# Router logits widened to two blocks, new PE filler matmuls, and a later place for the first expert's gated-bias sums and the last expert's combines

A Trainium2 kernel in raw Bass, reviewed for correctness before it was run.

## The reference

~~~python
import jax, jax.numpy as jnp
from jax import lax
import numpy as np
D_MODEL = 1024
BATCH = 1
SEQ = 256
DEPTH = 1
DEC_BATCH = 8
DEC_SEQ = 8
PAST_LEN = 2048
PAGE_SIZE = 128
LRU_WIDTH = D_MODEL
LRU_HEADS = 16
LRU_BLOCK = LRU_WIDTH // LRU_HEADS
LRU_C = 8.0
CONV_A_WIDTH = 4
SC_WIDTH = D_MODEL
CONV_B_WIDTH = 3
IN_WIDTH = 2 * LRU_WIDTH + 3 * SC_WIDTH + 2 * D_MODEL
N_EXPERTS = 32
TOP_K = 4
D_FF = D_MODEL
SWIGLU_LIMIT = 7.0
SWIGLU_ALPHA = 1.702
MOE_BLOCK = 128
LN_EPS = 1e-5
DEEPNORM_ALPHA = (2.0 * DEPTH) ** 0.25
DEEPNORM_BETA = (8.0 * DEPTH) ** -0.25
kernel_name = "hawk_shortconv_moe_deepnorm_step"
def layernorm(x, g, b):
    xf = x.astype(jnp.float32)
    mu = jnp.mean(xf, axis=-1, keepdims=True)
    var = jnp.mean(jnp.square(xf - mu), axis=-1, keepdims=True)
    y = (xf - mu) * lax.rsqrt(var + LN_EPS) * g.astype(jnp.float32) + b.astype(jnp.float32)
    return y.astype(x.dtype)
def causal_dwconv(x, buf, w):
    width = w.shape[0]
    s = x.shape[1]
    xp = jnp.concatenate([buf.astype(x.dtype), x], axis=1)
    y = xp[:, 0:s] * w[0]
    for k in range(1, width):
        y = y + xp[:, k:k + s] * w[k]
    return y, xp[:, -(width - 1):]
def rglru(x, wa, ba, wx, bx, lam, h0):
    bsz, s, _ = x.shape
    xb = x.reshape(bsz, s, LRU_HEADS, LRU_BLOCK)
    r = jax.nn.sigmoid((jnp.einsum("bshi,hij->bshj", xb, wa).reshape(bsz, s, LRU_WIDTH) + ba).astype(jnp.float32))
    i = jax.nn.sigmoid((jnp.einsum("bshi,hij->bshj", xb, wx).reshape(bsz, s, LRU_WIDTH) + bx).astype(jnp.float32))
    log_a = -LRU_C * r * jax.nn.softplus(-lam.astype(jnp.float32))
    a = jnp.exp(log_a)
    b = jnp.sqrt(-jnp.expm1(2.0 * log_a)) * (i * x.astype(jnp.float32))
    b = b.at[:, 0].add(a[:, 0] * h0.astype(jnp.float32))
    def combine(left, right):
        a_l, b_l = left
        a_r, b_r = right
        return a_l * a_r, a_r * b_l + b_r
    _, h = lax.associative_scan(combine, (a, b), axis=1)
    return h.astype(x.dtype), h[:, -1].astype(x.dtype)
def moe_ffn(x, router_w, router_b, w_gu, b_gu, w_down, b_down):
    bsz, s, d = x.shape
    t = bsz * s
    x2 = x.reshape(t, d)
    logits = x2.astype(jnp.float32) @ router_w.astype(jnp.float32) + router_b.astype(jnp.float32)
    top_vals, top_idx = lax.top_k(logits, TOP_K)
    gates = jax.nn.softmax(top_vals, axis=-1).astype(x.dtype)
    n_assign = t * TOP_K
    flat_e = top_idx.reshape(n_assign).astype(jnp.int32)
    flat_tok = jnp.repeat(jnp.arange(t, dtype=jnp.int32), TOP_K)
    flat_w = gates.reshape(n_assign)
    order = jnp.argsort(flat_e)
    sorted_e = flat_e[order]
    counts = jnp.zeros((N_EXPERTS,), jnp.int32).at[flat_e].add(1)
    padded = (counts + MOE_BLOCK - 1) // MOE_BLOCK * MOE_BLOCK
    start = jnp.cumsum(counts) - counts
    end_pad = jnp.cumsum(padded)
    start_pad = end_pad - padded
    dest = start_pad[sorted_e] + jnp.arange(n_assign, dtype=jnp.int32) - start[sorted_e]
    n_blocks = -(-n_assign // MOE_BLOCK) + N_EXPERTS
    n_rows = n_blocks * MOE_BLOCK
    row_tok = jnp.full((n_rows,), t, jnp.int32).at[dest].set(flat_tok[order])
    row_w = jnp.zeros((n_rows,), x.dtype).at[dest].set(flat_w[order])
    block_e = jnp.minimum(
        jnp.searchsorted(end_pad, jnp.arange(n_blocks, dtype=jnp.int32) * MOE_BLOCK, side="right"),
        N_EXPERTS - 1)
    x_rows = jnp.concatenate([x2, jnp.zeros((1, d), x.dtype)], axis=0)[row_tok]
    x_rows = x_rows.reshape(n_blocks, MOE_BLOCK, d)
    def expert_block(args):
        xb, e = args
        gu = xb @ w_gu[e] + b_gu[e]
        gate = jnp.minimum(gu[:, :D_FF], SWIGLU_LIMIT)
        up = jnp.clip(gu[:, D_FF:], -SWIGLU_LIMIT, SWIGLU_LIMIT)
        h = (up + 1.0) * (gate * jax.nn.sigmoid(SWIGLU_ALPHA * gate))
        return h @ w_down[e] + b_down[e]
    y_rows = lax.map(expert_block, (x_rows, block_e)).reshape(n_rows, d)
    y = jax.ops.segment_sum(y_rows * row_w[:, None], row_tok, num_segments=t + 1)[:t]
    return y.reshape(bsz, s, d)
def hybrid_layer(x, h0, conv_a_buf, sc_buf, w_in, b_in, conv_a_w, conv_a_b, lru_wa, lru_ba, lru_wx, lru_bx,
                 lru_lambda, conv_b_w, w_out, ln1_g, ln1_b, router_w, router_b, w_gu, b_gu, w_down, b_down,
                 ln2_g, ln2_b):
    proj = x @ w_in + b_in
    splits = [LRU_WIDTH, 2 * LRU_WIDTH, 2 * LRU_WIDTH + SC_WIDTH, 2 * LRU_WIDTH + 2 * SC_WIDTH,
              2 * LRU_WIDTH + 3 * SC_WIDTH, 2 * LRU_WIDTH + 3 * SC_WIDTH + D_MODEL]
    xa, ga, b_gate, c_gate, v_sc, m_a, m_b = jnp.split(proj, splits, axis=-1)
    xa_c, conv_a_new = causal_dwconv(xa, conv_a_buf, conv_a_w)
    h, h_last = rglru(xa_c + conv_a_b, lru_wa, lru_ba, lru_wx, lru_bx, lru_lambda, h0)
    y_a = h * jax.nn.gelu(ga)
    u_c, sc_new = causal_dwconv(c_gate * v_sc, sc_buf, conv_b_w)
    y_b = b_gate * u_c
    mixed = (jax.nn.sigmoid(m_a) * y_a + jax.nn.sigmoid(m_b) * y_b) @ w_out
    x = layernorm(DEEPNORM_ALPHA * x + mixed, ln1_g, ln1_b)
    x = layernorm(DEEPNORM_ALPHA * x + moe_ffn(x, router_w, router_b, w_gu, b_gu, w_down, b_down), ln2_g, ln2_b)
    return x, h_last, conv_a_new, sc_new
def setup_inputs(seed: int = 0) -> dict:
    key = jax.random.key(seed)
    ks = jax.random.split(key, 26)
    nrm = lambda k, shape, scale: scale * jax.random.normal(k, shape, jnp.float32)
    u = jax.random.uniform(ks[9], (DEPTH, LRU_WIDTH), jnp.float32, 0.9, 0.999)
    a0 = u ** (1.0 / LRU_C)
    lru_lambda = jnp.log(a0) - jnp.log1p(-a0)
    return {
        "x_prompt": nrm(ks[0], (BATCH, SEQ, D_MODEL), 1.0),
        "x_sample": nrm(ks[1], (DEC_BATCH, DEC_SEQ, D_MODEL), 1.0),
        "state_rglru_h": nrm(ks[2], (DEPTH, DEC_BATCH, LRU_WIDTH), 0.5),
        "state_rglru_conv": nrm(ks[3], (DEPTH, DEC_BATCH, CONV_A_WIDTH - 1, LRU_WIDTH), 1.0),
        "state_shortconv": nrm(ks[4], (DEPTH, DEC_BATCH, CONV_B_WIDTH - 1, SC_WIDTH), 1.0),
        "w_in": nrm(ks[5], (DEPTH, D_MODEL, IN_WIDTH), D_MODEL ** -0.5),
        "b_in": nrm(ks[6], (DEPTH, IN_WIDTH), 0.02),
        "conv_a_w": nrm(ks[7], (DEPTH, CONV_A_WIDTH, LRU_WIDTH), CONV_A_WIDTH ** -0.5),
        "conv_a_b": nrm(ks[8], (DEPTH, LRU_WIDTH), 0.02),
        "lru_wa": nrm(ks[10], (DEPTH, LRU_HEADS, LRU_BLOCK, LRU_BLOCK), LRU_BLOCK ** -0.5),
        "lru_ba": nrm(ks[11], (DEPTH, LRU_WIDTH), 0.02),
        "lru_wx": nrm(ks[12], (DEPTH, LRU_HEADS, LRU_BLOCK, LRU_BLOCK), LRU_BLOCK ** -0.5),
        "lru_bx": nrm(ks[13], (DEPTH, LRU_WIDTH), 0.02),
        "lru_lambda": lru_lambda,
        "conv_b_w": nrm(ks[14], (DEPTH, CONV_B_WIDTH, SC_WIDTH), CONV_B_WIDTH ** -0.5),
        "w_out": nrm(ks[15], (DEPTH, D_MODEL, D_MODEL), DEEPNORM_BETA * D_MODEL ** -0.5),
        "ln1_g": 1.0 + nrm(ks[16], (DEPTH, D_MODEL), 0.02),
        "ln1_b": nrm(ks[17], (DEPTH, D_MODEL), 0.02),
        "router_w": nrm(ks[18], (DEPTH, D_MODEL, N_EXPERTS), D_MODEL ** -0.5),
        "router_b": nrm(ks[19], (DEPTH, N_EXPERTS), 0.01),
        "w_gu": nrm(ks[20], (DEPTH, N_EXPERTS, D_MODEL, 2 * D_FF), D_MODEL ** -0.5),
        "b_gu": nrm(ks[21], (DEPTH, N_EXPERTS, 2 * D_FF), 0.02),
        "w_down": nrm(ks[22], (DEPTH, N_EXPERTS, D_FF, D_MODEL), DEEPNORM_BETA * D_FF ** -0.5),
        "b_down": nrm(ks[23], (DEPTH, N_EXPERTS, D_MODEL), 0.02),
        "ln2_g": 1.0 + nrm(ks[24], (DEPTH, D_MODEL), 0.02),
        "ln2_b": nrm(ks[25], (DEPTH, D_MODEL), 0.02),
    }
def reference(x_prompt, x_sample, state_rglru_h, state_rglru_conv, state_shortconv, w_in, b_in, conv_a_w,
              conv_a_b, lru_wa, lru_ba, lru_wx, lru_bx, lru_lambda, conv_b_w, w_out, ln1_g, ln1_b, router_w,
              router_b, w_gu, b_gu, w_down, b_down, ln2_g, ln2_b):
    xp, xs = x_prompt, x_sample
    bp = x_prompt.shape[0]
    hp_l, cp_l, sp_l, hs_l, cs_l, ss_l = [], [], [], [], [], []
    for l in range(DEPTH):
        params = (w_in[l], b_in[l], conv_a_w[l], conv_a_b[l], lru_wa[l], lru_ba[l], lru_wx[l], lru_bx[l],
                  lru_lambda[l], conv_b_w[l], w_out[l], ln1_g[l], ln1_b[l], router_w[l], router_b[l],
                  w_gu[l], b_gu[l], w_down[l], b_down[l], ln2_g[l], ln2_b[l])
        h0 = jnp.zeros((bp, LRU_WIDTH), xp.dtype)
        ca0 = jnp.zeros((bp, CONV_A_WIDTH - 1, LRU_WIDTH), xp.dtype)
        cb0 = jnp.zeros((bp, CONV_B_WIDTH - 1, SC_WIDTH), xp.dtype)
        xp, hp, cp, sp = hybrid_layer(xp, h0, ca0, cb0, *params)
        xs, hs, cs, ss = hybrid_layer(xs, state_rglru_h[l], state_rglru_conv[l], state_shortconv[l], *params)
        hp_l.append(hp); cp_l.append(cp); sp_l.append(sp)
        hs_l.append(hs); cs_l.append(cs); ss_l.append(ss)
    return (xp, xs, jnp.stack(hp_l), jnp.stack(cp_l), jnp.stack(sp_l), jnp.stack(hs_l), jnp.stack(cs_l),
            jnp.stack(ss_l))
_drawn_inputs = setup_inputs
def setup_inputs(seed=0):
    import zlib
    import numpy as np
    out = dict(_drawn_inputs(seed))
    spreads = {}
    factors = {'lru_ba': 8.0,
     'lru_bx': 7.129,
     'router_b': 3.084,
     'b_gu': 8.0,
     'b_down': 6.379,
     'ln2_g': 2.85,
     'ln2_b': 2.807}
    for name, (base, spread) in spreads.items():
        noise = np.random.default_rng([zlib.crc32(name.encode()), seed]).standard_normal(out[name].shape)
        drawn = base * np.exp(spread * noise) if base else spread * noise
        out[name] = __import__('jax').numpy.asarray(drawn.astype(out[name].dtype))
    for name, factor in factors.items():
        out[name] = (out[name] * factor).astype(out[name].dtype)
    return out
~~~

## The kernel before

This version passed the check below.

Parts that the change does not touch are left out, as marked.

~~~python
from contextlib import ExitStack
import concourse.bass as bass
from concourse import mybir
P = 128
D = 1024
KC = D // P
SEQ, DB, DS = 256, 8, 8
NS = DB * DS
T = SEQ + NS
TILES = [(0, P), (P, P), (2 * P, NS)]
IN_W = 7 * D
NP = 7 * KC
RING = 4
PB = 4
SLOTS, UNITS = 10, 6
WIDE = 4 * D
LOOP = 14
ALONE = (0, LOOP, LOOP + 2)
AHEAD = 3
NE, TOPK, FF = 32, 4, 1024
ROWS = 64
MAX_EXTRA = T * TOPK // ROWS
NB = (T + ROWS - 1) // ROWS
HALF = 512
ALPHA = 2.0 ** 0.25
EPS = 1e-5
LIMIT, SW_ALPHA = 7.0, 1.702
XA, GA, BG, CG, V, MA, MB = range(7)
ORDER = [XA, CG, V, GA, BG, MA, MB]
CAW, CAB, LBA, LBX, LAM, CBW, BIN = 0, 32, 40, 48, 56, 64, 88
NPRM = BIN + 7 * KC
ALU = mybir.AluOpType
ACT = mybir.ActivationFunctionType
AX_X = mybir.AxisListType.X
# ... lines 35 to 39 left out
XB, TB, CB = 2, 3, (4, 6, 4)
NEXT_LAST = ((1, 6), (0, 4), (2, 2))
LAST_SUMS = ((1, 6), (0, 4), (2, 0))
T_ORDER = (2, 0, 1)
XT_BANK = {2: 5, 0: 0, 1: 2}
LG_BANK = {2: 4, 0: 5, 1: 0}
PREV, LIST = LOOP - 1, 24
LOWEST, HIGHEST = -3.0e38, 3.0e38
# ... lines 48 to 54 left out
def hybrid_layer(nc, x_prompt, x_sample, state_h, state_conv, state_sc, w_in, b_in, conv_a_w,
# ... lines 56 to 60 left out
    with ctx:
        def sb(name, shape, dt=F32):
            return ctx.enter_context(nc.sbuf_tensor(name, shape, dt))
        def sem(name):
            return ctx.enter_context(nc.semaphore(name))
        base = -(-nc.sbuf_base // 32) * 32
        size = (nc.sbuf_usable_end - base) // 32 * 32
        ctx.enter_context(nc.sbuf_tensor("arena", [P, size // 4], F32))
        slot = 4 * WIDE
        XT, X1 = SLOTS * slot, SLOTS * slot + 12 * D
        MID = X1 + 12 * D
        MID_SIZE = 10 * D
        at = [MID + MID_SIZE]
        def place(name, shape, offset, dt=F32):
            return nc.alloc_sbuf_tensor_at(name, shape, dt, offset=base + offset)
        def small_tile(name, shape, dt=F32):
# ... lines 77 to 101 left out
        so = in_dsm(KC * 54).rearrange("p (c r) -> p c r", c=KC)
        x_tok = place("x_tok", [P, 3, D], XT)
        x1 = place("x1", [P, 3, D], X1)
        y_acc = x_tok
        wab = x1[:, 0:2, :].rearrange("p a (c n) -> p a c n", c=KC)
        st_rows = x1[:, 2, :]
        x_hi = place("x_hi", [P, KC, T], 6 * slot, F32R)
        x_lo = place("x_lo", [P, KC, T], 6 * slot + 10 * D, F32R)
        ln_b = place("ln_b", [P, D], 7 * slot)[:, :]
        ln_g = place("ln_g", [P, D], 7 * slot + 4 * D)[:, :]
        mixT = place("mixT", [P, KC, T], MID)
        xT = place("xT", [P, KC, T], MID)
        so_rows = x_tok[0:54, 0, :]
        bias4 = small_tile("bias4", [P, 3, HALF], F32R)
        onehot = small_tile("onehot", [P, 3, ROWS])
        posT4 = small_tile("posT4", [P, T], F32R)
        ident = small_tile("ident", [P, P])
        onehotT = small_tile("onehotT", [P, 2, T], F32R)
        upper = place("upper", [P, P], at[0] - 8 * T)
        ones = place("ones", [P, P], at[0] - 8 * T + 4 * P)
        rb = place("rb", [P, NE], at[0] - 8 * T + 8 * P)
        upper_r = place("upper_r", [P, P], at[0] - 8 * T + 8 * P + 4 * NE, F32R)
        ones_r = place("ones_r", [P, P], at[0] - 8 * T + 12 * P + 4 * NE, F32R)
        iota = small_tile("iota", [P, ROWS])[:, :]
        rw = small_tile("rw", [P, KC, NE])
        esel4 = place("esel4", [P, 2, 2, ROWS], at[0] - 4 * KC * NE, F32R)
        posm = small_tile("posm", [P, 3, NE])
        gate = small_tile("gate", [P, 3, NE])
        where4 = small_tile("where4", [P, 2, NE])
        row_at = small_tile("row_at", [P, NB + 1])
        shift = small_tile("shift", [P, NB + 1])[:, :]
        items = small_tile("items", [1, 2, LIST], I32)
        pairs = small_tile("pairs", [1, 4], I32)
        stat = small_tile("stat", [P, 3, 2, 6])
        mv = small_tile("mv", [P, 3, 8])
        small = small_tile("small", [P, 8])
        row_no = small_tile("row_no", [P, 1])
        print('ARENA',size,at[0])
        PS = ctx.enter_context(nc.psum_tensor("PS", [P, 8, HALF], F32))
        tiles = place("tiles", [P, 12 * T + 2 * P], 5 * slot)
        bgt, cgt, vt, gel, tma, tmb, xc, tr, ti, rr, aa, sq = (tiles[:, i * T:(i + 1) * T] for i in range(12))
        wcur = tiles[:, 12 * T:12 * T + 2 * P].rearrange("p (a n) -> p a n", a=2)
        hh = vt
        uc = cgt
        xa_p, xa_s = xa_pad[:, 0:259], xa_pad[:, 259:347].rearrange("p (b s) -> p b s", b=DB)
        cv_p, cv_s = cv_pad[:, 0:258], cv_pad[:, 258:338].rearrange("p (b s) -> p b s", b=DB)
        def halves(ap):
            return ap.rearrange("p (a n) -> p a n", a=2)
        def pr(t):
            return t[:, 0:SEQ]
        def sm(t):
            return t[:, SEQ:T].rearrange("p (b s) -> p b s", b=DB)
        mid = place("mid", [P, MID_SIZE // 4], MID)
        xg_sb, xgT_f = (mid[:, i * HALF:(i + 1) * HALF] for i in range(2))
        ys = place("ys", [P, 2, HALF], MID + 8 * HALF, F32R)
        def y_rows(a, low):
            first = ROWS * (a ^ low)
            return ys[first:first + ROWS, a, :]
        th = mid[:, 4 * HALF:5 * HALF]
        hT_f = th
        gT_hi = place("gT_hi", [P, T], MID + 8 * HALF, F32R)
        gT_lo = place("gT_lo", [P, T], MID + 8 * HALF + 4 * T, F32R)
        gate4 = mid[:, 4 * HALF - 3 * P:4 * HALF].rearrange("p (t h e) -> p t h e", t=3, h=4)
        xgT = xgT_f.rearrange("p (j a r) -> p j a r", j=4, a=2)
# ... lines 166 to 188 left out
        x_in = sem("x_in")
        prm_in, st_in, wab_in, misc_in, ln_in = (sem(n) for n in
                                                 ("prm_in", "st_in", "wab_in", "misc_in", "ln_in"))
        raw_in = [sem(f"raw_in{j}") for j in range(RING)]
        hi_ok, lo_ok = sem("hi_ok"), sem("lo_ok")
        wout_in = [sem(f"wout_in{j}") for j in range(4)]
        bias_in, bias_hi, bias_ok = sem("bias_in"), sem("bias_hi"), sem("bias_ok")
        ln2_in = sem("ln2_in")
        last_in = [sem(f"last_in{h}") for h in range(4)]
# ... lines 198 to 201 left out
        gates_done, gates_taken = sem("gates_done"), sem("gates_taken")
        wcur_ok = sem("wcur_ok")
        prm_ok = sem("prm_ok")
        xa_free, cv_free, xc_ok, block_ok = sem("xa_free"), sem("cv_free"), sem("xc_ok"), sem("block_ok")
        t_ok, sq_ok = sem("t_ok"), sem("sq_ok")
        xlo_ok = sem("xlo_ok")
        wout_done, shifted = sem("wout_done"), sem("shifted")
        so_turned, so_ok = sem("so_turned"), sem("so_ok")
        var_ok, std_ok, x1_ok = sem("var_ok"), sem("std_ok"), sem("x1_ok")
        x1_turned, x1T_ok, lg_done, lg_taken = (sem(n) for n in ("x1_turned", "x1T_ok", "lg_done", "lg_taken"))
        top_ok, exp_ok = sem("top_ok"), sem("exp_ok")
        mask_ok, rank_done, gate_ok = sem("mask_ok"), sem("rank_done"), sem("gate_ok")
        consts_r, cnt_done = sem("consts_r"), sem("cnt_done")
        pos_ok, pos_turned, posT_ok = sem("pos_ok"), sem("pos_turned"), sem("posT_ok")
        g4_ok, gate_turned, gT_ok = sem("g4_ok"), sem("gate_turned"), sem("gT_ok")
        tab_ok, tab_done, items_ok = sem("tab_ok"), sem("tab_done"), sem("items_ok")
        oh_ok = sem("oh_ok")
        xg_done, xg_ok, tx_done, xgT_ok = (sem(n) for n in ("xg_done", "xg_ok", "tx_done", "xgT_ok"))
        spread_done, ohT_ok = sem("spread_done"), sem("ohT_ok")
        used = sem("used")
        gm_ok, th_ok, h_ok, ht_done, hT_ok, yhi_ok, ylo_ok = (
            sem(n) for n in ("gm_ok", "th_ok", "h_ok", "ht_done", "hT_ok", "yhi_ok", "ylo_ok"))
        c_done, c_taken = sem("c_done"), sem("c_taken")
        out_ok, out_sem, so_out = sem("out_ok"), sem("out_sem"), sem("so_out")
        sum_ok, mean_ok, square_ok, spread2_ok, root_ok = (
# ... lines 227 to 235 left out
        def placed(n):
# ... lines 237 to 239 left out
            n -= UNITS * (NE - 2)
            return (NE - 2 + n // 4, n % 4) if n < 8 else (NE - 2 + (n - 8) // 2, 4 + n % 2)
        def landed(n, it):
            twice = 2 if (n - UNITS * LOOP) % SLOTS < 2 else 1
            return it * (16 * twice) + 16 * (n // SLOTS + 1 + (n % SLOTS < 4))
        def rows_in(i):
            return i + 1 if i < LOOP + 2 else i + 2
        @block.sync
        def _(sp):
# ... lines 249 to 272 left out
            for src, n in ((conv_a_w, 32), (conv_a_b, 8), (lru_ba, 8), (lru_bx, 8), (lru_lambda, 8), (conv_b_w, 24)):
                v = src[0] if n > 8 else src
                sp.dma_start(vrows[rows:rows + n, 0, :], v.rearrange("a (c p) -> (a c) p", p=P)).then_inc(prm_in, 16)
                rows += n
# ... lines 277 to 290 left out
                    sp.dma_start(bias_raw[rows, 0:2 * HALF].rearrange("p (b n) -> p b n", b=2),
                                 b_gu[0].rearrange("e (b a n) -> a e b n", a=2, b=2)[a]).then_inc(bias_in, 16)
                    sp.dma_start(bias_raw[rows, 2 * HALF:3 * HALF],
                                 b_down[0, :, a * HALF:(a + 1) * HALF]).then_inc(bias_in, 16)
            for q in range(4, NP):
                load_piece(q)
                if q % 4 == 3 and q < 7 + 4 * KC:
                    k = (q - 7) // 4
                    if k == 6:
                        sp.wait_ge(bias_ok, 1)
                    load_half(k // 2, k % 2)
            sp.dma_start(rw[:, :, :], router_w[0].rearrange("(k p) e -> p k e", p=P)).then_inc(misc_in, 16)
            sp.dma_start(rb[:, :], router_b[0:1, :].to_broadcast([P, NE])).then_inc(misc_in, 16)
            sp.dma_start(ln_g, ln1_g[0:1, :].to_broadcast([P, D])).then_inc(ln_in, 16)
            for j in range(4):
                if j < 2:
                    sp.wait_ge(lo_ok, NP - 2 + 2 * j)
                else:
                    sp.wait_ge(proj_done, NP - 6 + 2 * j)
                sp.dma_start(slot_out[:, j], wout_v[:, 2 * j:2 * j + 2, :]).then_inc(wout_in[j], 16)
            sp.wait_ge(proj_done, NP)
            load_unit(4)
            sp.dma_start(ln_b, ln1_b[0:1, :].to_broadcast([P, D])).then_inc(ln_in, 16)
            load_unit(6)
            sp.wait_ge(block_ok, KC + 1)
# ... lines 316 to 346 left out
            sp.wait_ge(used, n_more * (2 * UNITS) + (UNITS * NE - SLOTS + 1))
            sp.dma_start(ln2g, ln2_g[0:1, :].to_broadcast([P, D])).then_inc(ln2_in, 16)
            sp.dma_start(ln2b, ln2_b[0:1, :].to_broadcast([P, D])).then_inc(ln2_in, 16)
            for q, (t, _) in enumerate(LAST_SUMS):
                t0, n = TILES[t]
                sp.wait_ge(out_ok, q + 1)
                dst = y_prompt[0, t0:t0 + n, :] if t < 2 else y_sample.rearrange("b s d -> (b s) d")
                sp.dma_start(dst, x1[0:n, t, :]).then_inc(out_sem, 16)
            sp.wait_ge(out_sem, 48)
        @block.gpsimd
        def _(pool):
            pool.memset(ident[:, :], 0.0).then_inc(pool_own, 1)
            pool.memset(upper[:, :], 1.0).then_inc(pool_own, 1)
            pool.memset(ones[:, :], 1.0).then_inc(const_ok, 1)
            pool.wait_ge(pool_own, 2)
            pool.affine_select(out=ident[:, :], in_=ident[:, :], compare_op=ALU.not_equal, fill=1.0,
                               base=0, pattern=[[-1, P]], channel_multiplier=1).then_inc(const_ok, 1)
            pool.affine_select(out=upper[:, :], in_=upper[:, :], compare_op=ALU.is_gt, fill=0.0,
                               base=0, pattern=[[1, P]], channel_multiplier=-1).then_inc(const_ok, 1)
            pool.memset(wab, 0.0).then_inc(zero_ok, 1)
            pool.iota(iota, pattern=[[1, ROWS]], base=1, channel_multiplier=0,
                      allow_small_or_imprecise_dtypes=True).then_inc(const_ok, 1)
            pool.iota(row_no[:, :], pattern=[[0, 1]], base=0, channel_multiplier=1,
                      allow_small_or_imprecise_dtypes=True).then_inc(const_ok, 1)
        @block.scalar
        def _(act):
            def split_high(q):
                act.wait_ge(raw_in[q % RING], 16 * (q // RING + 1))
                if q >= RING:
                    act.wait_ge(proj_done, q - RING + 1)
                act.activation(w_hi[:, q % RING], raw[:, q % RING], ACT.Copy).then_inc(hi_ok, 1)
            split_high(0)
            for k in range(KC):
# ... lines 380 to 426 left out
            def turned(q):
# ... lines 428 to 432 left out
                else:
                    src = PS[:, b, :].rearrange("p (k m) -> p k m", m=n)
                act.activation(xT[:, :, t0:t0 + n], src, ACT.Copy).then_inc(x1T_ok, 1)
            act.wait_ge(wout_done, 1)
            act.activation(x1[0:NS, 2, HALF:D], PS[64:64 + NS, 4, :], ACT.Copy).then_inc(shifted, 1)
# ... lines 438 to 467 left out
            act.wait_ge(gate_turned, 1)
            act.activation(gT_hi[:, :], PS[:, 7, 0:T], ACT.Copy).then_inc(gT_ok, 1)
            def one_expert(i, it):
                act.wait_ge(gm_ok, 2 * it + (i + 1))
# ... lines 472 to 503 left out
            act.activation(th_last, PS[:, TB, :], ACT.Copy, scale=0.5).then_inc(hT_ok, 1)
            for missing, bank in ((2, XB), (0, 1)):
                act.wait_ge(used, 2 * UNITS * n_more + (UNITS * NE - missing))
                for a in range(2):
                    act.activation(y_rows(a, 0), PS[64 * a:64 * a + 64, bank, :], ACT.Copy).then_inc(yhi_ok, 1)
            for q, (t, _) in enumerate(LAST_SUMS):
                n = TILES[t][1]
                act.wait_ge(sum_ok, q + 1)
                act.activation(mean[0:n, t:t + 1], total[0:n, t:t + 1], ACT.Copy, scale=-1.0 / D).then_inc(mean_ok, 1)
                act.wait_ge(mean_ok, q + 1)
                act.activation(squares[0:n, :], y_acc[0:n, t, :], ACT.Square, bias=mean[0:n, t:t + 1],
                               accum_out=square[0:n, t:t + 1]).then_inc(square_ok, 1)
            act.wait_ge(spread2_ok, 1)
            act.activation(root, spread, ACT.Sqrt).then_inc(root_ok, 1)
            act.wait_ge(so_out, 96)
        @block.tensor
        def _(pe):
            mm = pe.matmul
            def keep_busy(n, bank):
                for _ in range(n):
                    mm(PS[:, bank, 0:P], ones[:, :], ones[:, :], start=True, stop=True)
            pe.wait_ge(const_ok, 1)
            keep_busy(24, 7)
            pe.wait_ge(const_ok, 5)
            pe.wait_ge(x_in, 32)
            for k in range(KC):
                if k >= 6:
                    pe.wait_ge(proj_taken, k - 5)
                    pe.wait_ge(xlo_ok, k - 5)
                for t, (t0, n) in enumerate(TILES):
                    last = pe.transpose(PS[:, k % 6, t0:t0 + n], x_tok[0:n, t, k * P:(k + 1) * P], ident[0:n, 0:n])
                last.then_inc(x_turned, 1)
            pe.wait_ge(prm_in, 112)
# ... lines 537 to 543 left out
            with pe.Fori(0, KC // PB) as g:
                for q in range(7 * PB):
# ... lines 546 to 548 left out
                    for k in range(KC):
                        if q == 0 and k == KC - 1:
                            pe.wait_ge(xlo_ok, KC)
                        for n, (w, x) in enumerate(((w_hi, x_hi), (w_hi, x_lo), (w_lo, x_hi))):
# ... lines 553 to 555 left out
                    if j == 6:
# ... lines 557 to 559 left out
                        for a in range(2):
                            mm(PS[:, 6 + a, 0:T], wcur[:, a, :], xc, start=True, stop=True).then_inc(gates_done, 1)
            pe.wait_ge(proj_taken, KC + 7 * KC)
            def project(t, a, ks):
                t0, n = TILES[t]
                out = PS[64 * a:64 * a + n, 4, :] if t == 2 else PS[0:n, 2 * t + a, :]
                for k in ks:
                    last = mm(out, mixT[:, k, t0:t0 + n], slot_out[:, k // 2, k % 2, a * HALF:(a + 1) * HALF],
                              start=(k == 0), stop=(k == KC - 1))
                return last
# ... lines 570 to 581 left out
                project(t, a, range(KC)).then_inc(wout_done, 1)
            def turn_x1(q):
                n = TILES[T_ORDER[q]][1]
                pe.wait_ge(x1_ok, q + 1)
                for k in range(KC):
                    b = XT_BANK[T_ORDER[q]] + (k * n) // HALF
                    o = (k * n) % HALF
                    last = pe.transpose(PS[:, b, o:o + n], x1[0:n, T_ORDER[q], k * P:(k + 1) * P], ident[0:n, 0:n])
                last.then_inc(x1_turned, 1)
            def logits(q):
                t = T_ORDER[q]
                t0, n = TILES[t]
                out = PS[0:n, LG_BANK[t], t * NE:(t + 1) * NE]
                mm(out, ones[0:1, 0:n], rb[0:1, :], start=True, stop=False)
                if q == 2:
                    keep_busy(2, 1)
                pe.wait_ge(x1T_ok, q + 1)
                for k in range(KC):
                    last = mm(out, xT[:, k, t0:t0 + n], rw[:, k, :], start=False, stop=(k == KC - 1))
                return last
            pe.wait_ge(misc_in, 32)
            turn_x1(0)
            turn_x1(1)
            pe.wait_ge(gates_taken, 2 + 2 * KC)
            for k in range(KC):
                last = pe.transpose(PS[0:54, 6 + k // 4, (k % 4) * P:(k % 4 + 1) * P], so[:, k, :], ident[:, :])
            last.then_inc(so_turned, 1)
            logits(0).then_inc(lg_done, 1)
            logits(1).then_inc(lg_done, 1)
            keep_busy(3, 1)
            turn_x1(2)
            logits(2).then_inc(lg_done, 1)
            keep_busy(2, 1)
            pe.wait_ge(mask_ok, 1)
            pe.wait_ge(consts_r, 1)
            mm(PS[:, 5, 0:3 * NE], upper_r[:, :], mask[:, :, :].rearrange("p t e -> p (t e)"), start=True, stop=False)
            mm(PS[:, 5, NE:3 * NE], ones_r[:, :], mask[:, 0:2, :].rearrange("p t e -> p (t e)"),
               start=False, stop=False)
            mm(PS[:, 5, 2 * NE:3 * NE], ones_r[:, :], mask[:, 0, :], start=False, stop=True).then_inc(rank_done, 1)
            for t in range(3):
                last = mm(PS[:, 4, 3 * NE:4 * NE], ones_r[:, :], mask[:, t, :], start=(t == 0), stop=(t == 2))
            last.then_inc(cnt_done, 1)
            pe.wait_ge(so_ok, 1)
            def gather(count):
                pe.wait_ge(oh_ok, count)
                for t, (t0, n) in enumerate(TILES):
                    for a in range(2):
                        last = mm(PS[64 * a:64 * a + 64, XB, :], onehot[0:n, t, :],
                                  x1[0:n, t, a * HALF:(a + 1) * HALF], start=(t == 0), stop=(t == 2))
                last.then_inc(xg_done, 1)
            def turn_x(src, done):
                for v in range(2):
                    for j in range(2):
                        last = pe.transpose(PS[:, TB, (2 * v + j) * P:(2 * v + j + 1) * P],
                                            src[:, 2 * P * v + j:2 * P * (v + 1):2], ident[:, :])
                last.then_inc(done, 1)
            def turn_h(src, done):
                for j in range(4):
                    last = pe.transpose(PS[:, TB, j * P:(j + 1) * P], src[:, j:HALF:4], ident[:, :])
                last.then_inc(done, 1)
            def combine(t, par, bank):
                t0, n = TILES[t]
                for a in range(2):
                    last = mm(PS[0:n, bank + a, :], onehotT[:, par, t0:t0 + n], ys[:, a, :], start=True, stop=True)
                last.then_inc(c_done, 1)
            gather(1)
            def turn_tables():
                pe.wait_ge(pos_ok, 1)
                for t, (t0, n) in enumerate(TILES):
                    last = pe.transpose(PS[:, 6, t0:t0 + n], pos4[0:n, t], ident[0:n, 0:n])
                last.then_inc(pos_turned, 1)
                pe.wait_ge(g4_ok, 1)
# ... lines 654 to 657 left out
                for a in range(2):
                    last = mm(PS[0:1, 5, 128 + a * NE:128 + (a + 1) * NE], tabc[:, a:a + 1], ident[:, 0:NE],
                              start=True, stop=True)
                last.then_inc(tab_done, 1)
            def unit(n, it):
# ... lines 663 to 666 left out
            def add_bias(par):
                for b in range(2):
                    mm(PS[:, b, :], chosen(par), bias4[:, b, :], start=True, stop=False)
            def gated_bias(t, bank):
                t0, n = TILES[t]
                for a in range(2):
                    rows = slice(64 * a, 64 * a + 64)
                    mm(PS[0:n, bank + a, :], gT_hi[rows, t0:t0 + n], bias4[rows, 2, :], start=True, stop=False)
                    last = mm(PS[0:n, bank + a, :], gT_lo[rows, t0:t0 + n], bias4[rows, 2, :], start=False, stop=True)
                last.then_inc(c_done, 1)
            def one_expert(i, it):
                s, n = i % 2, UNITS * i
                def sum_up(t):
                    if i == 0:
                        gated_bias(t, CB[t])
                    else:
                        combine(t, 1 - s, CB[t])
                if i in ALONE:
                    add_bias(s)
                if i == 0:
                    pe.wait_ge(xg_ok, 1)
                    turn_x(xg_sb, tx_done)
                pe.wait_ge(xgT_ok, 2 * it + rows_in(i))
                for u in range(4):
                    if i == 0 and u == 2:
                        turn_tables()
                    w = unit(n + u, it)
                    for j in range(2):
                        for b in range(2):
                            for a in range(2):
                                o = 2 * D * j + (2 * b + a) * HALF
                                last = mm(PS[64 * a:64 * a + 64, b, :], xgT[:, 2 * (u % 2) + j, u // 2, :],
                                          w[:, o:o + HALF], start=False, stop=(u == 3 and j == 1))
                    last.then_inc(used, 1)
                if i == 0:
                    pe.wait_ge(posT_ok, 1)
                mm(PS[:, TB, 0:T], chosen(s), posT4[:, :], start=True, stop=True).then_inc(spread_done, 1)
                if i > 0:
                    pe.wait_ge(ylo_ok, 2 * it + i)
                if i + 1 < NE:
                    gather(2 * it + (rows_in(i) + 1))
                if i == 0:
                    pe.wait_ge(gT_ok, 2)
                else:
                    pe.wait_ge(c_taken, 6 * it + 3 * i)
                    pe.wait_ge(ohT_ok, 2 * it + i)
                sum_up(2)
                pe.wait_ge(ohT_ok, 2 * it + (i + 1))
                pe.wait_ge(h_ok, 2 * it + (i + 1))
                turn_h(th, ht_done)
                sum_up(1)
                if i + 1 < NE:
                    if i + 1 not in ALONE:
                        add_bias(1 - s)
                    pe.wait_ge(xg_ok, 2 * it + (rows_in(i) + 1))
                    pe.wait_ge(hT_ok, 2 * it + (i + 1))
                    turn_x(xg_sb, tx_done)
                pe.wait_ge(c_taken, 6 * it + (3 * i + 1))
                sum_up(0)
                pe.wait_ge(hT_ok, 2 * it + (i + 1))
                for u in range(2):
                    w = unit(n + 4 + u, it)
                    for j in range(4):
                        for a in range(2):
                            last = mm(PS[64 * a:64 * a + 64, XB, :], hT[:, j, u, :],
                                      w[:, j * D + a * HALF:j * D + (a + 1) * HALF],
                                      start=(u == 0 and j == 0), stop=(u == 1 and j == 3))
                    last.then_inc(used, 1)
            for i in range(LOOP):
                one_expert(i, 0)
            pe.wait_ge(items_ok, 1)
            n_loop = pe.value_load(pairs[0:1, 0:1], min_val=1, max_val=1 + MAX_EXTRA // 2)
            n_more = pe.value_load(pairs[0:1, 1:2], min_val=0, max_val=MAX_EXTRA // 2)
            with pe.Fori(0, n_loop) as it:
                for i in range(LOOP, LOOP + 2):
                    one_expert(i, it)
            pe.wait_ge(ylo_ok, 2 * n_more + (LOOP + 2))
            gather(2 * n_more + rows_in(LOOP + 2))
            pe.wait_ge(xg_ok, 2 * n_more + rows_in(LOOP + 2))
            turn_x(xg_sb, tx_done)
            for i in range(LOOP + 2, NE - 2):
                one_expert(i, n_more)
            def gate_up(n):
                for u in range(4):
                    w = unit(n + u, n_more)
                    for j in range(2):
                        for b in range(2):
                            for a in range(2):
                                o = 2 * D * j + (2 * b + a) * HALF
                                last = mm(PS[64 * a:64 * a + 64, b, :], xgT[:, 2 * (u % 2) + j, u // 2, :],
                                          w[:, o:o + HALF], start=False, stop=(u == 3 and j == 1))
                    last.then_inc(used, 1)
            def spread(s):
                mm(PS[:, TB, 0:T], chosen(s), posT4[:, :], start=True, stop=True).then_inc(spread_done, 1)
            def down(w, h, u, rows, bank):
                for j in rows:
                    for a in range(2):
# ... lines 764 to 772 left out
            gather(twice + rows_in(i))
            pe.wait_ge(c_taken, 6 * n_more + 3 * (i - 1))
            pe.wait_ge(ohT_ok, twice + (i - 1))
            combine(2, 1, CB[2])
# ... lines 777 to 783 left out
            turn_x(xg_sb, tx_done)
            pe.wait_ge(c_taken, 6 * n_more + (3 * (i - 1) + 1))
            combine(0, 1, CB[0])
            pe.wait_ge(xgT_ok, twice + rows_in(i))
            gate_up(n + 4)
            spread(1)
            down(unit(n + 8, n_more), hT, 0, range(4), XB).then_inc(used, 1)
            pe.wait_ge(ohT_ok, twice + (i + 1))
            pe.wait_ge(h_ok, twice + (i + 1))
            turn_h(th_last, ht_done)
            down(unit(n + 9, n_more), hT, 1, range(4), XB).then_inc(used, 1)
            pe.wait_ge(hT_ok, twice + (i + 1))
            for u in range(2):
                w = ring[:, (n + 10 + u) % SLOTS, :]
                for half in range(2):
                    pe.wait_ge(last_in[2 * u + half], 16)
                    last = down(w, hT_last, u, (2 * half, 2 * half + 1), 1)
                    if u == 0 and half == 0:
                        pe.wait_ge(ylo_ok, twice + i)
                        pe.wait_ge(c_taken, 6 * n_more + 3 * i)
                        for t, bank in NEXT_LAST:
                            combine(t, 0, bank)
                last.then_inc(used, 1)
            for q, (t, bank) in enumerate(LAST_SUMS):
                pe.wait_ge(c_taken, 6 * n_more + (3 * i + q + 1))
            for a in range(2):
                pe.wait_ge(ylo_ok, 2 * n_more + (NE + a))
                for t, bank in LAST_SUMS:
                    t0, n = TILES[t]
                    last = mm(PS[0:n, bank + a, :], onehotT[:, 1, t0:t0 + n], ys[:, a, :], start=True, stop=True)
                    if a == 1:
                        last.then_inc(c_done, 1)
        @block.vector
        def _(dve):
# ... lines 818 to 824 left out
            dve.wait_ge(const_ok, 3)
            dve.tensor_copy(upper_r[:, :], upper[:, :])
            dve.tensor_copy(ones_r[:, :], ones[:, :]).then_inc(consts_r, 1)
            split_low(0)
            for k in range(KC):
# ... lines 830 to 861 left out
            for c in range(KC):
# ... lines 863 to 925 left out
                if c == 1:
                    dve.wait_ge(bias_hi, 1)
                    for a in range(2):
                        rows = slice(64 * a + 32, 64 * a + 64)
                        whole = bias4[rows, :, :].rearrange("p b n -> p (b n)")
                        last = dve.tensor_tensor(whole, bias_raw[rows, :], whole.bitcast(F32), ALU.subtract)
                    last.then_inc(bias_ok, 1)
            def statistics(t, n, src, h):
                link(dve.bn_stats(stat[0:n, t, h, :], src[:, h, :]))
# ... lines 935 to 951 left out
            for q, t in enumerate(T_ORDER):
                n = TILES[t][1]
                for h in range(2):
                    dve.wait_ge(wout_done, 1 if t == 2 else 2 * t + 2 + h)
                    cols = slice(h * HALF, (h + 1) * HALF)
                    if t == 2 and h == 1:
# ... lines 958 to 1016 left out
            link(dve.reciprocal(es, es))
            dve.tensor_tensor(gate[:, :, :], ek, es.unsqueeze(2).to_broadcast([P, 3, NE]), ALU.mult).then_inc(gate_ok, 1)
            dve.wait_ge(gate_ok, 1)
            dve.tensor_copy(gate4, gate[:, :, :].unsqueeze(2).to_broadcast([P, 3, 4, NE])).then_inc(g4_ok, 1)
            dve.wait_ge(cnt_done, 1)
            cnt = PS[:, 4, 3 * NE:4 * NE]
            link(dve.tensor_scalar(ext, cnt, float(ROWS), None, ALU.is_gt))
# ... lines 1024 to 1039 left out
            dve.tensor_scalar(items[0:1, 1, 3:LIST], PS[0:1, 5, 128 + NE:128 + NE + LIST - 3], -1.0, float(NB),
                              ALU.mult, ALU.add).then_inc(items_ok, 1)
            def add(t, e, count, bank):
                n = TILES[t][1]
                dve.wait_ge(c_done, count)
# ... lines 1045 to 1048 left out
            def part(i):
                return dve.value_load(items[0:1, 1, ds(i, 1)], min_val=0, max_val=NB)
            def begin(t, count, bank):
                n = TILES[t][1]
                dve.wait_ge(c_done, count)
                return stt(halves(y_acc[0:n, t, :]), halves(x1[0:n, t, :]), ALPHA, PS[0:n, bank:bank + 2, :],
                           ALU.mult, ALU.add)
            def low_part(count, bank=XB, halfway=False):
                for a in range(2):
                    dve.wait_ge(yhi_ok, count * 2 + (a - 1))
# ... lines 1059 to 1062 left out
            def one_expert(i, it, before, row, following):
                s = i % 2
                if i == 0:
                    dve.wait_ge(gT_ok, 1)
                    dve.tensor_tensor(gT_lo[:, :], PS[:, 7, 0:T], gT_hi[:, :].bitcast(F32), ALU.subtract)\
                       .then_inc(gT_ok, 1)
                elif i != LOOP + 2:
                    low_part(2 * it + i)
# ... lines 1071 to 1073 left out
                dve.wait_ge(used, 2 * UNITS * it + (UNITS * i + 4))
                dve.tensor_scalar(gm, gm, LIMIT, None, ALU.min).then_inc(gm_ok, 1)
                link(dve.tensor_scalar(up, up, LIMIT, -LIMIT, ALU.min, ALU.max))
                dve.wait_ge(spread_done, 2 * it + (i + 1))
# ... lines 1078 to 1084 left out
                for q, t in enumerate((2, 1, 0)):
                    count = 6 * it + (3 * i + q + 1)
                    last = begin(t, count, CB[t]) if i == 0 else add(t, before, count, CB[t])
                    last.then_inc(c_taken, 1)
            for i in range(LOOP):
                one_expert(i, 0, i - 1, row_at[:, 0:1], (i + 1,))
# ... lines 1091 to 1108 left out
            def activate(s, units, count, h):
                dve.wait_ge(used, 2 * UNITS * n_more + units)
                dve.tensor_scalar(gm, gm, LIMIT, None, ALU.min).then_inc(gm_ok, 1)
                link(dve.tensor_scalar(up, up, LIMIT, -LIMIT, ALU.min, ALU.max))
                dve.wait_ge(spread_done, count)
# ... lines 1114 to 1123 left out
            for q, t in enumerate((2, 1, 0)):
                add(t, i - 2, 6 * n_more + (3 * (i - 1) + q + 1), CB[t]).then_inc(c_taken, 1)
            activate(1, UNITS * (i - 1) + 8, twice + (i + 1), th_last)
            low_part(twice + i)
            for q, (t, bank) in enumerate(NEXT_LAST):
                add(t, i - 1, 6 * n_more + (3 * i + q + 1), bank).then_inc(c_taken, 1)
            low_part(twice + NE, 1, True)
            dve.memset(mv[NS:P, 2, :], 1.0)
# ... lines 1132 to 1156 left out
_INS = ["x_prompt", "x_sample", "state_rglru_h", "state_rglru_conv", "state_shortconv", "w_in", "b_in", "conv_a_w",
        "conv_a_b", "lru_wa", "lru_ba", "lru_wx", "lru_bx", "lru_lambda", "conv_b_w", "w_out", "ln1_g", "ln1_b",
        "router_w", "router_b", "w_gu", "b_gu", "w_down", "b_down", "ln2_g", "ln2_b"]
_OUTS = [(1, SEQ, D), (DB, DS, D), (1, 1, D), (1, 1, 3, D), (1, 1, 2, D), (1, DB, D), (1, DB, 3, D), (1, DB, 2, D)]
def kernel(**inputs):
# ... lines 1162 to 1167 left out
    for name in _INS:
        a = _np.ascontiguousarray(inputs[name])
        arrays[f"in_{name}"] = a
        args.append(nc.dram_tensor(f"in_{name}", a.shape, _mybir.dt.from_np(a.dtype), kind="ExternalInput").ap())
    for i, shape in enumerate(_OUTS):
        args.append(nc.dram_tensor(f"out_{i}", shape, _mybir.dt.float32, kind="ExternalOutput").ap())
# ... lines 1174 to 1177 left out
~~~

## The change

The change keeps the tensor engine busier through the router and the start of the expert phase. Router matmuls run on 64 moving columns instead of 32, with a zero pad after the router bias. The fp32 filler multiplies after the projection become 512-column float32r ones. For expert 0 the gated-bias sums leave the path to `turn_h` and `turn_x` and go around the second down unit, so the hidden activations and the next gather are served first. In the last expert the combines move behind the second half unit.

~~~diff
--- before.py
+++ after.py
@@ -118,11 +118,11 @@
         ident = small_tile("ident", [P, P])
         onehotT = small_tile("onehotT", [P, 2, T], F32R)
         upper = place("upper", [P, P], at[0] - 8 * T)
         ones = place("ones", [P, P], at[0] - 8 * T + 4 * P)
-        rb = place("rb", [P, NE], at[0] - 8 * T + 8 * P)
-        upper_r = place("upper_r", [P, P], at[0] - 8 * T + 8 * P + 4 * NE, F32R)
-        ones_r = place("ones_r", [P, P], at[0] - 8 * T + 12 * P + 4 * NE, F32R)
+        rb = place("rb", [P, 2 * NE], at[0] - 8 * T + 8 * P)
+        upper_r = place("upper_r", [P, P], at[0] - 8 * T + 8 * P + 8 * NE, F32R)
+        ones_r = place("ones_r", [P, P], at[0] - 8 * T + 12 * P + 8 * NE, F32R)
         iota = small_tile("iota", [P, ROWS])[:, :]
         rw = small_tile("rw", [P, KC, NE])
         esel4 = place("esel4", [P, 2, 2, ROWS], at[0] - 4 * KC * NE, F32R)
         posm = small_tile("posm", [P, 3, NE])
@@ -135,9 +135,8 @@
         stat = small_tile("stat", [P, 3, 2, 6])
         mv = small_tile("mv", [P, 3, 8])
         small = small_tile("small", [P, 8])
         row_no = small_tile("row_no", [P, 1])
-        print('ARENA',size,at[0])
         PS = ctx.enter_context(nc.psum_tensor("PS", [P, 8, HALF], F32))
         tiles = place("tiles", [P, 12 * T + 2 * P], 5 * slot)
         bgt, cgt, vt, gel, tma, tmb, xc, tr, ti, rr, aa, sq = (tiles[:, i * T:(i + 1) * T] for i in range(12))
         wcur = tiles[:, 12 * T:12 * T + 2 * P].rearrange("p (a n) -> p a n", a=2)
@@ -210,9 +209,9 @@
         var_ok, std_ok, x1_ok = sem("var_ok"), sem("std_ok"), sem("x1_ok")
         x1_turned, x1T_ok, lg_done, lg_taken = (sem(n) for n in ("x1_turned", "x1T_ok", "lg_done", "lg_taken"))
         top_ok, exp_ok = sem("top_ok"), sem("exp_ok")
         mask_ok, rank_done, gate_ok = sem("mask_ok"), sem("rank_done"), sem("gate_ok")
-        consts_r, cnt_done = sem("consts_r"), sem("cnt_done")
+        consts_r, cnt_done, pad_ok = sem("consts_r"), sem("cnt_done"), sem("pad_ok")
         pos_ok, pos_turned, posT_ok = sem("pos_ok"), sem("pos_turned"), sem("posT_ok")
         g4_ok, gate_turned, gT_ok = sem("g4_ok"), sem("gate_turned"), sem("gT_ok")
         tab_ok, tab_done, items_ok = sem("tab_ok"), sem("tab_done"), sem("items_ok")
         oh_ok = sem("oh_ok")
@@ -299,9 +298,9 @@
                     if k == 6:
                         sp.wait_ge(bias_ok, 1)
                     load_half(k // 2, k % 2)
             sp.dma_start(rw[:, :, :], router_w[0].rearrange("(k p) e -> p k e", p=P)).then_inc(misc_in, 16)
-            sp.dma_start(rb[:, :], router_b[0:1, :].to_broadcast([P, NE])).then_inc(misc_in, 16)
+            sp.dma_start(rb[:, 0:NE], router_b[0:1, :].to_broadcast([P, NE])).then_inc(misc_in, 16)
             sp.dma_start(ln_g, ln1_g[0:1, :].to_broadcast([P, D])).then_inc(ln_in, 16)
             for j in range(4):
                 if j < 2:
                     sp.wait_ge(lo_ok, NP - 2 + 2 * j)
@@ -363,8 +362,9 @@
                                base=0, pattern=[[-1, P]], channel_multiplier=1).then_inc(const_ok, 1)
             pool.affine_select(out=upper[:, :], in_=upper[:, :], compare_op=ALU.is_gt, fill=0.0,
                                base=0, pattern=[[1, P]], channel_multiplier=-1).then_inc(const_ok, 1)
             pool.memset(wab, 0.0).then_inc(zero_ok, 1)
+            pool.memset(rb[:, NE:], 0.0).then_inc(pad_ok, 1)
             pool.iota(iota, pattern=[[1, ROWS]], base=1, channel_multiplier=0,
                       allow_small_or_imprecise_dtypes=True).then_inc(const_ok, 1)
             pool.iota(row_no[:, :], pattern=[[0, 1]], base=0, channel_multiplier=1,
                       allow_small_or_imprecise_dtypes=True).then_inc(const_ok, 1)
@@ -518,8 +518,11 @@
             act.wait_ge(so_out, 96)
         @block.tensor
         def _(pe):
             mm = pe.matmul
+            def keep_warm(n, bank):
+                for _ in range(n):
+                    mm(PS[:, bank, :], ones_r[:, :], bias4[:, 0, :], start=True, stop=True)
             def keep_busy(n, bank):
                 for _ in range(n):
                     mm(PS[:, bank, 0:P], ones[:, :], ones[:, :], start=True, stop=True)
             pe.wait_ge(const_ok, 1)
@@ -590,38 +593,43 @@
                 last.then_inc(x1_turned, 1)
             def logits(q):
                 t = T_ORDER[q]
                 t0, n = TILES[t]
-                out = PS[0:n, LG_BANK[t], t * NE:(t + 1) * NE]
+                out = PS[0:n, LG_BANK[t], t * NE:(t + 2) * NE]
                 mm(out, ones[0:1, 0:n], rb[0:1, :], start=True, stop=False)
                 if q == 2:
-                    keep_busy(2, 1)
+                    keep_warm(3, 1)
                 pe.wait_ge(x1T_ok, q + 1)
                 for k in range(KC):
-                    last = mm(out, xT[:, k, t0:t0 + n], rw[:, k, :], start=False, stop=(k == KC - 1))
+                    blocks = min(2, KC - k)
+                    last = mm(out[:, 0:blocks * NE], xT[:, k, t0:t0 + n],
+                              rw[:, k:k + blocks, :].rearrange("p a e -> p (a e)"), start=False, stop=(k == KC - 1))
                 return last
             pe.wait_ge(misc_in, 32)
+            pe.wait_ge(pad_ok, 1)
+            pe.wait_ge(consts_r, 1)
+            pe.wait_ge(bias_ok, 1)
             turn_x1(0)
             turn_x1(1)
             pe.wait_ge(gates_taken, 2 + 2 * KC)
             for k in range(KC):
                 last = pe.transpose(PS[0:54, 6 + k // 4, (k % 4) * P:(k % 4 + 1) * P], so[:, k, :], ident[:, :])
             last.then_inc(so_turned, 1)
             logits(0).then_inc(lg_done, 1)
             logits(1).then_inc(lg_done, 1)
-            keep_busy(3, 1)
+            keep_warm(1, 1)
             turn_x1(2)
             logits(2).then_inc(lg_done, 1)
-            keep_busy(2, 1)
+            keep_warm(5, 1)
             pe.wait_ge(mask_ok, 1)
-            pe.wait_ge(consts_r, 1)
             mm(PS[:, 5, 0:3 * NE], upper_r[:, :], mask[:, :, :].rearrange("p t e -> p (t e)"), start=True, stop=False)
             mm(PS[:, 5, NE:3 * NE], ones_r[:, :], mask[:, 0:2, :].rearrange("p t e -> p (t e)"),
                start=False, stop=False)
             mm(PS[:, 5, 2 * NE:3 * NE], ones_r[:, :], mask[:, 0, :], start=False, stop=True).then_inc(rank_done, 1)
             for t in range(3):
                 last = mm(PS[:, 4, 3 * NE:4 * NE], ones_r[:, :], mask[:, t, :], start=(t == 0), stop=(t == 2))
             last.then_inc(cnt_done, 1)
+            keep_warm(3, 1)
             pe.wait_ge(so_ok, 1)
             def gather(count):
                 pe.wait_ge(oh_ok, count)
                 for t, (t0, n) in enumerate(TILES):
@@ -685,8 +693,9 @@
                     add_bias(s)
                 if i == 0:
                     pe.wait_ge(xg_ok, 1)
                     turn_x(xg_sb, tx_done)
+                    keep_warm(2, 7)
                 pe.wait_ge(xgT_ok, 2 * it + rows_in(i))
                 for u in range(4):
                     if i == 0 and u == 2:
                         turn_tables()
@@ -704,35 +713,42 @@
                 if i > 0:
                     pe.wait_ge(ylo_ok, 2 * it + i)
                 if i + 1 < NE:
                     gather(2 * it + (rows_in(i) + 1))
-                if i == 0:
-                    pe.wait_ge(gT_ok, 2)
-                else:
+                if i > 0:
                     pe.wait_ge(c_taken, 6 * it + 3 * i)
                     pe.wait_ge(ohT_ok, 2 * it + i)
-                sum_up(2)
+                    sum_up(2)
                 pe.wait_ge(ohT_ok, 2 * it + (i + 1))
                 pe.wait_ge(h_ok, 2 * it + (i + 1))
                 turn_h(th, ht_done)
-                sum_up(1)
+                if i > 0:
+                    sum_up(1)
                 if i + 1 < NE:
                     if i + 1 not in ALONE:
                         add_bias(1 - s)
                     pe.wait_ge(xg_ok, 2 * it + (rows_in(i) + 1))
                     pe.wait_ge(hT_ok, 2 * it + (i + 1))
                     turn_x(xg_sb, tx_done)
-                pe.wait_ge(c_taken, 6 * it + (3 * i + 1))
-                sum_up(0)
+                if i > 0:
+                    pe.wait_ge(c_taken, 6 * it + (3 * i + 1))
+                    sum_up(0)
                 pe.wait_ge(hT_ok, 2 * it + (i + 1))
                 for u in range(2):
+                    if i == 0 and u == 1:
+                        pe.wait_ge(gT_ok, 2)
+                        sum_up(2)
+                        sum_up(1)
                     w = unit(n + 4 + u, it)
                     for j in range(4):
                         for a in range(2):
                             last = mm(PS[64 * a:64 * a + 64, XB, :], hT[:, j, u, :],
                                       w[:, j * D + a * HALF:j * D + (a + 1) * HALF],
                                       start=(u == 0 and j == 0), stop=(u == 1 and j == 3))
                     last.then_inc(used, 1)
+                if i == 0:
+                    pe.wait_ge(c_taken, 1)
+                    sum_up(0)
             for i in range(LOOP):
                 one_expert(i, 0)
             pe.wait_ge(items_ok, 1)
             n_loop = pe.value_load(pairs[0:1, 0:1], min_val=1, max_val=1 + MAX_EXTRA // 2)
@@ -797,9 +813,9 @@
                 w = ring[:, (n + 10 + u) % SLOTS, :]
                 for half in range(2):
                     pe.wait_ge(last_in[2 * u + half], 16)
                     last = down(w, hT_last, u, (2 * half, 2 * half + 1), 1)
-                    if u == 0 and half == 0:
+                    if u == 0 and half == 1:
                         pe.wait_ge(ylo_ok, twice + i)
                         pe.wait_ge(c_taken, 6 * n_more + 3 * i)
                         for t, bank in NEXT_LAST:
                             combine(t, 0, bank)
~~~

## The check

The check is the build for the chip, then a run in the instruction-level simulator with its race detector on. The run must end, and the outputs must be finite and agree with the reference within bounds. The ways it can end:

A. it passes
B. a data race: two accesses to the same memory (SBUF, PSUM or DRAM) that nothing orders, a PSUM bank conflict among them
C. a semaphore race: a wait that different increments can meet, or an increment or clear that is not ordered with a wait and can change what the wait sees
D. deadlock or hang: instructions wait on each other for ever, whether the build finds the cycle, the simulator stops, or the run times out
E. NaN or inf turns up in an output or on the way
F. wrong values: finite, but they differ from the reference by more than the check allows
G. a read of memory that was never written or still holds another tile's data, or an access out of bounds
H. the build refuses the kernel: no space, an operand or instruction that the hardware rules do not allow, or a check of the builder such as low-precision accumulation
I. the chip stops the program with an error

## The review, before the run

**Layout.** `onehotT` takes 8·T = 2560 bytes. The constants inside it now end at 12P + 8NE + 4P = 2304, so they fit. `rb[:, NE:]` is zeroed by Pool under `pad_ok`. The DMA writes only `rb[:, 0:NE]`. PE waits on both. Safe.

**Logits.** Columns 0..31 collect xT_k·rw_k for all eight k, because `blocks` falls to 1 at k = 7. Columns 32..63 hold finite junk. Outputs are bank 4 columns 64..127, bank 5 columns 0..63 and bank 0 columns 32..95. The count columns 96..127 of bank 4 are restarted with `start=True` after `mask_ok`. Safe.

**Fillers.** `keep_warm` reads `ones_r` and `bias4`, covered by the new waits on `consts_r` and `bias_ok`.
- Bank 1 is free after `logits(1)`, which waits for `x1T_ok` 2. `add_bias` later restarts it on PE.
- `keep_warm(2, 7)` follows `so_ok` and precedes `turn_tables`.
- `ones_r` lies in the parity-1 half of `onehotT`, which DVE should not overwrite before expert 1's spread. Safe.

**Last expert.** The combines now follow the matmul that carries `used` for u = 0. The u = 1 increment still covers them, and the final y copies wait for the full count. Banks 6/7, 4/5 and 2/3 do not touch the down output in bank 1. Safe.

**Expert 0, progress.** `c_done` still counts t = 2, 1, 0. DVE can give `c_taken` 1 as soon as `sum_up(2)` has run, and nothing PE needs before that point depends on it. `gT_ok` 2 is still awaited before banks 4 to 7 are written. DVE finishes its table and count reads before that increment. No deadlock seen.

**Expert 0, SBUF reuse: the least trusted place.** `gT_hi` is placed at `MID + 8 * HALF` (1280 bytes) and `gT_lo` directly after it. `ys` is placed at the same `MID + 8 * HALF`, 4096 bytes. The gate tables therefore lie inside the buffer for the expert outputs.

`gated_bias(0, ...)` reads `gT_hi[rows, 0:128]` (MID+4096..4608) and `gT_lo[rows, 0:128]` (MID+5376..5888). ACT's first high copy, `y_rows(0, 0)`, writes `ys[0:64, 0, :]`, which is MID+4096..6144 on partitions 0..63. Both reads with a = 0 fall inside it. DVE's low part later writes partitions 64..127 of the same bytes.

In the old order all three `sum_up` calls preceded the down matmuls. A wait on `used` 6 therefore proved that the tables had been read. Now `sum_up(2)` and `sum_up(1)` still come before the sixth increment, but the code is `last.then_inc(used, 1)`, then `pe.wait_ge(c_taken, 1)`, then `sum_up(0)`.

ACT's copy for expert 0 is in an omitted range. The visible tail copies wait only on `used`. The copy must also come before ACT's next `gm_ok` wait: DVE runs `low_part(1)`, which needs `yhi_ok`, before it issues that `gm_ok`. So the copy sits at the end of ACT's expert 0, most likely behind `used >= 6`.

`c_taken` 1 holds back PE and does nothing to ACT. In expert 0 the only signal after the late reads is `c_done` 3, which goes to DVE and does not gate the ACT copy. PE's reads of `gT_hi`/`gT_lo` and ACT's write of `ys` are unordered. In time they fall together, since both start at the sixth `used`. Values could also be corrupted, but the race detector should speak first.

The forecast could fail if the omitted ACT lines also wait on `c_done` or `c_taken`. The old order gave no reason for such a wait.

Chances: A 13%, B 76%, C 2%, D 2%, E 1%, F 4%, G 1%, H 1%, I 0%.

Forecast: B

## The result

The version failed with a data race.

~~~text
RaceCondition: Single-core race (core 0)
WRITE(ys_89) without proper synchronization with prior op READ(gT_hi_90) which is PE instruction #1639, but this WRITE is only synchronized with PE instructions through #1638.
Prior Instruction I-3078 :  PE Matmult wait:S[c_taken]>=1 out=[dt.float32@PS_set+2048:[[4096, 128], [1, 512]]] in=[dt.float32r@bias4_63_set+1024:[[1536, 64], [1, 512]], dt.float32r@gT_hi_90_set:[[320, 64], [1, 128]]] start_tensor_calc=True stop_tensor_calc=False tile_size=(64, 128) tile_position=(0, 0) 
Current Instruction I-1432 : ACT Activation wait:S[used]>=6 out=[dt.float32r@ys_89_set:[[1024, 64], [1, 512]]] in=[dt.float32@PS_set+1024:[[4096, 64], [1, 512]], 0, 1, 0] func=ActivationFunctionType.Copy  update:S[yhi_ok]++1
~~~

## The repair

A later version passed the same check. Against the failing version:

~~~diff
--- before.py
+++ after.py
@@ -734,26 +734,26 @@
                     sum_up(0)
                 pe.wait_ge(hT_ok, 2 * it + (i + 1))
                 for u in range(2):
                     if i == 0 and u == 1:
                         pe.wait_ge(gT_ok, 2)
                         sum_up(2)
                         sum_up(1)
                     w = unit(n + 4 + u, it)
                     for j in range(4):
+                        if i == 0 and u == 1 and j == 2:
+                            pe.wait_ge(c_taken, 1)
+                            sum_up(0)
                         for a in range(2):
                             last = mm(PS[64 * a:64 * a + 64, XB, :], hT[:, j, u, :],
                                       w[:, j * D + a * HALF:j * D + (a + 1) * HALF],
                                       start=(u == 0 and j == 0), stop=(u == 1 and j == 3))
                     last.then_inc(used, 1)
-                if i == 0:
-                    pe.wait_ge(c_taken, 1)
-                    sum_up(0)
             for i in range(LOOP):
                 one_expert(i, 0)
             pe.wait_ge(items_ok, 1)
             n_loop = pe.value_load(pairs[0:1, 0:1], min_val=1, max_val=1 + MAX_EXTRA // 2)
             n_more = pe.value_load(pairs[0:1, 1:2], min_val=0, max_val=MAX_EXTRA // 2)
             with pe.Fori(0, n_loop) as it:
                 for i in range(LOOP, LOOP + 2):
                     one_expert(i, it)
             pe.wait_ge(ylo_ok, 2 * n_more + (LOOP + 2))
~~~

## Which parts matter

Each of these was run through the same check:

- only the part of the repair at lines 743 to 743 (from `for a in range(2):`) of the failing version: failed with a data race ("PsumBankConflict: PSUM bank conflict (core 0): DVE READ(PS) and the earlier PE WRITE(PS) both use PSUM bank 4, partitions 0-31, and nothing orders them: the earlier instruction is PE instruction #1644 and engine DVE is only synchronized with PE instructions through #1638. Two engines may not access one 2048-byte PSUM bank within the same 32-partition quadrant at the same time, reads included and whether or not their bytes overlap (here partitions 0-127 on PE and 0-127 on DVE): the bank is one single-ported RAM per partition and the hardware does not arbi")
- only the part of the repair at lines 748 to 750 (from `if i == 0:`) of the failing version: deadlocked ("DeadlockException: Deadlock detected! / simulate(): machine quiescent with 26 timeline(s) still parked — deadlock: /   core 0 I-1435: parked on SemWait { wait: SyncWait { sync_type: semaphore, id: 189, ant_name: Some("gm_ok"), wait_mode: sem_ge_imm, wait_value: Some(2), wait_reg: None }, receive_overhead_ns: 8 }")

## Why

**The shared bytes.** `gT_hi` is placed at `MID + 8 * HALF` and `gT_lo` at `MID + 8 * HALF + 4 * T`. `ys` is placed at `MID + 8 * HALF` too. With HALF = 512 and T = 320, `gT_hi` starts at MID+4096, `gT_lo` at MID+5376, and `ys[:, 0, :]` covers MID+4096 to MID+6144. The gate tables of expert 0 must therefore be dead before the first expert output is copied into `ys`.

**What guarded this before.** In the passing version all three `sum_up` calls of expert 0 came before the down matmuls. `used` rises four times in gate/up and twice in down. ACT's wait for `used` 6 thus implied that every `gated_bias` matmul had finished.

**What the change did.** It put `pe.wait_ge(c_taken, 1)` and `sum_up(0)` after the loop whose second trip raises `used` to 6. The tool's operands fit this:
- The PE output at PS+2048 is bank 4, which is `CB[0]`.
- The stationary operand is `gT_hi` on 64 partitions, columns 0 to 127, at MID+4096 to MID+4608.
- The ACT instruction waits `S[used]>=6`, reads bank 2 (`XB`) and writes the first half of `ys` on 64 partitions.

ACT is ordered only through PE #1638, the last down matmul. The late read is #1639. The a = 0 read of `gT_lo`, at MID+5376 to MID+5888, lies in the same write. `c_taken` 1 holds back PE and does nothing for ACT. DVE's later low part was ordered, because DVE waits for `c_done` 3 in expert 0 before it enters expert 1.

**The repair.** It is one move with two halves. The wait and `sum_up(0)` now stand before the j = 2 matmuls of the second down unit, and the trailing copy is removed. The sixth `used` increment sits on a matmul issued after the table reads, and matmuls complete in program order, so ACT's existing wait covers them. This cures the race.

**The runs of parts.** Neither half passes alone.
- With only the insertion, `sum_up(0)` runs twice. The early four matmuls become #1635 to #1638, the remaining down matmuls #1639 to #1642, and the trailing copy #1643 to #1646. DVE's wait for `c_done` 3 is met at #1638, so it reads bank 4 while #1644, the trailing copy's last write to bank 4, is unordered. That is the printed message, and its 128 partitions on DVE fit t = 0.
- With only the removal, `c_done` stops at 2 after expert 0. In DVE's code the wait for `c_done` 3 in expert 0 comes before `low_part` and the second `gm_ok` in expert 1. In PE's code the next `c_done` comes from expert 1's combine, behind `pe.wait_ge(ylo_ok, 2 * it + i)`, which `low_part` must raise. DVE and PE hold each other, and ACT stays parked on `gm_ok` 2, as printed. The message shows this wait alone and does not name its engine; ACT is the engine whose printed code waits on `gm_ok`. The other two waits are read from the code, and the lines where `low_part` raises `ylo_ok` are left out.

**Not involved.** The widened logits, `pad_ok`, the `keep_warm` fillers and the last expert's moved combines are unchanged by the repair, and the repaired version passed with them.

**Not settled.** No run shows whether values would have come out wrong, or whether another place inside the second unit, such as j = 0 or j = 3, also passes (not run).

## On a chip

Yes, it could do harm: the Trainium skill page "Trainium Architecture — The Big Picture" says that engines run in parallel and are ordered only by semaphores. Here ACT's copy waits for the sixth `used`, and nothing orders that copy against PE's late matmuls, which are issued after the matmul that raises it. If ACT's copy landed first, the a = 0 matmuls would use expert outputs in place of gate weights and give wrong sums, finite if those outputs are, in the first 512 columns of the first 128 tokens. No chip run is shown.

## The review in hindsight

The forecast was right, and the review named the same two accesses as the tool. The deciding steps were working out the byte ranges of `gT_hi`, `gT_lo` and `ys` from their `place` offsets, and then counting that `last.then_inc(used, 1)` now came before `sum_up(0)`. ACT's copy was in omitted lines. The review placed it by the chain `yhi_ok`, `low_part(1)`, `gm_ok` and expected a wait on `used` 6, which the tool text confirms.

There is one small loose end. The review says "DVE's low part later writes partitions 64..127 of the same bytes" without saying whether that write is ordered. It is: DVE waits for `c_done` 3 in expert 0's `begin` loop before `low_part` in expert 1, so only the ACT write raced.

## What to carry to other kernels

When work is moved past an instruction that raises a semaphore, list every waiter on that semaphore and ask which earlier reads each wait was standing in for. Compute byte ranges from the placement offsets: names whose ranges overlap share those bytes, and a wait meant for one of them may be all that protects the other. A wait added in front of the moved work holds back the engine that executes it, not the engine that reuses the memory, so that engine still needs to wait on a signal raised when the last read has completed. Where an increment belongs to the moved work, removing the old place and adding the new one must go together, as the deadlock and the bank conflict of the two half repairs show.
